# A change to a kernel

A Trainium2 kernel in raw Bass. Each change is traced through the code before it is run; then its result is given, and at the end why.

## The inputs

From the reference program:

~~~python
D_MODEL = 1024
BATCH = 1
SEQ = 128
DEPTH = 2
DEC_BATCH = 1
DEC_SEQ = 512
PAST_LEN = 128
GRID_W = 64
EPS = 1e-6
N_MOD = 6
SSD_HEADDIM = 64
SSD_HEADS = D_MODEL // SSD_HEADDIM
SSD_INNER = SSD_HEADS * SSD_HEADDIM
SSD_GROUPS = 2
SSD_STATE = 128
SSD_CONV_W = 3
SSD_CHUNK = 128
SSD_XBC = SSD_INNER + 2 * SSD_GROUPS * SSD_STATE
SC_WIDTH = D_MODEL
SC_CONV_W = 3
MIX0_IN = SSD_INNER + SSD_XBC + 2 * SSD_HEADS + 3 * SC_WIDTH
MIX0_OUT = SSD_INNER + SC_WIDTH
NA_HEAD_DIM = 64
NA_HEADS = D_MODEL // NA_HEAD_DIM
NA_INNER = NA_HEADS * NA_HEAD_DIM
NA_KH = 8
NA_KW = 16
Q_BLOCK = 128
D_FF = ((8 * D_MODEL // 3 + 255) // 256) * 256
FFN_CONV_W = 3
N_SSD_LAYERS = (DEPTH + 1) // 2
N_NA_LAYERS = DEPTH // 2
kernel_name = 'hybrid_ssd_conv_natten_prefix_dit_step'
~~~

The reference program's inputs, by name, type and shape:

~~~text
x_prompt: float32 [1, 128, 1024]
x_sample: float32 [1, 512, 1024]
state_ssd: float32 [1, 1, 2, 16, 64, 128]
cache_k: float32 [1, 1, 128, 16, 64]
cache_v: float32 [1, 1, 128, 16, 64]
c: float32 [1, 1024]
c_ctx: float32 [1024]
ada_w: float32 [2, 1024, 6144]
ada_b: float32 [2, 6144]
norm_mix_g: float32 [2, 1024]
norm_ffn_g: float32 [2, 1024]
ssd_w_in: float32 [1, 1024, 5664]
ssd_conv_w: float32 [1, 3, 1536]
ssd_conv_b: float32 [1, 1536]
ssd_dt_bias: float32 [1, 2, 16]
ssd_a_log: float32 [1, 2, 16]
ssd_d: float32 [1, 2, 16]
ssd_norm_g: float32 [1, 1024]
sc_conv_w: float32 [1, 3, 1024]
mix0_w_out: float32 [1, 2048, 1024]
na_w_qkv: float32 [1, 1024, 3072]
na_rpb: float32 [1, 16, 15, 31]
na_w_out: float32 [1, 1024, 1024]
ffn_w_gate: float32 [2, 1024, 2816]
ffn_w_up: float32 [2, 1024, 2816]
ffn_conv_w: float32 [2, 3, 2816]
ffn_w_down: float32 [2, 2816, 1024]
final_norm_g: float32 [1024]
~~~

## The kernel

This version passes the check below. Parts that the changes do not touch are left out, as marked.

~~~python
from contextlib import ExitStack, contextmanager
import concourse.bass as bass
from concourse import mybir
F32 = mybir.dt.float32
F32R = mybir.dt.float32r
I32 = mybir.dt.int32
ALU = mybir.AluOpType
ACT = mybir.ActivationFunctionType
P = 128
D = 1024
C = D // P
NCTX, NLAT = 128, 512
PAD = 4
LAT0 = NCTX + PAD
T = LAT0 + NLAT
HALF = T // 2
NB0 = HALF - LAT0
HEADS, HD, NS = 16, 64, 128
GROUPS = 2
LC = NLAT // P
NC = LC + 1
EPS = 1e-6
GRID_W = 64
ROWS = NLAT // GRID_W
QW, SPAN = 16, 32
# ... lines 26 to 30 left out
FF = 2816
FC = FF // P
FA = 12
FB = FC - FA
KINDS = 5
K_DA, K_SUM, K_DT, K_END, K_DEC = range(KINDS)
RAW, RING = 2, 4
MODS = 6
DEPTH = 2
OUT_ACT, OUT_DVE = (0, 2), (1, 3, 4)
OWN = 3
# ... lines 42 to 47 left out
MIX_SLOTS = 4 * C
OUT_SLOTS = 2 * C
QKV_SLOTS = 3 * C
NA_SLOTS = C
SLOT_IN = 0
SLOT_MIX = SLOT_IN + IN_SLOTS
SLOT_OUT = SLOT_MIX + MIX_SLOTS
FFN_SLOTS = 2 * FC + 2 * 2 * C
SLOT_FFN = [SLOT_OUT + OUT_SLOTS, SLOT_OUT + OUT_SLOTS + FFN_SLOTS + QKV_SLOTS + NA_SLOTS]
SLOT_QKV = SLOT_FFN[0] + FFN_SLOTS
SLOT_NA = SLOT_QKV + QKV_SLOTS
ALL_SLOTS = SLOT_FFN[1] + FFN_SLOTS
TILE_MIX = IN_SLOTS
TILE_OUT = TILE_MIX + MIX_SLOTS
FFN_TILES = 2 * FC + 2 * C
TILE_FFN = [TILE_OUT + C, TILE_OUT + C + FFN_TILES + QKV_SLOTS + C]
TILE_QKV = TILE_FFN[0] + FFN_TILES
TILE_NA = TILE_QKV + QKV_SLOTS
# ... lines 66 to 68 left out
R_C, R_CCTX, R_NMIX, R_NFFN, R_FIN, R_SNORM, R_CW, R_CB = 0, 8, 16, 32, 48, 56, 64, 100
R_ADAB, R_SCW = P, P + 96
R_FW = [2 * P, 3 * P]
XBC = 12
WIN = [32, 24, 8, 0]
# ... lines 74 to 78 left out
    def did(self, ins):
        ins.then_inc(self.sem, 1)
        self.n += 1
    def wait(self):
        self.eng.wait_ge(self.sem, self.base + self.n)
    def then_wait(self, ins):
        self.did(ins)
        self.wait()
    @contextmanager
    def loop(self, count, per):
        start = self.base + self.n
        with self.eng.Fori(0, count) as i:
            self.base, self.n = start + i * per, 0
            yield i
            assert self.n == per, f"steps per iteration: {self.n}"
        self.base, self.n = start + count * per, 0
def trunk(nc, x_prompt, x_sample, state_ssd, cache_k, cache_v, c, c_ctx, ada_w, ada_b, norm_mix_g, norm_ffn_g,
# ... lines 96 to 100 left out
    with ExitStack() as ctx:
# ... lines 102 to 110 left out
        act_hi = sb("act_hi", [P, C * T], F32R)
# ... lines 112 to 123 stand in the diff
        csil_w = sb("csil_w", [P, C, ADA_COLS])
# ... lines 125 to 129 left out
        mod = sb("mod", [P, DEPTH * MODS, C, 2])
        scale_a = sb("scale_a", [P, C, 2])
# ... lines 132 to 135 left out
        def at(name, off, shape, dt=F32):
            n = 4
            for s in shape[1:]:
                n *= s
            assert off + n <= arena_bytes, (name, off + n, arena_bytes)
            return nc.alloc_sbuf_tensor_at(name, shape, dt, offset=at_base + off)
# ... lines 142 to 144 left out
        AFTER = X0 + CT
        ROW = 2592
# ... lines 147 to 155 left out
        rinv = at("rinv", AFTER + ROW, [P, T])
# ... lines 157 to 159 left out
        acc = at("acc", N0, [P, T])
# ... lines 161 to 166 stand in the diff
        first += [nc.alloc_sbuf_tensor_at(f"first{5 + n}", [P, C, 2 * P], F32, offset=first_lo_at + n * 2 * C * P * 4) for n in range(2)]
        xs = at("xs", 0, [P, C * T])
        xs_lo = at("xs_lo", 0, [P, C * T], F32R)
# ... lines 170 to 204 left out
        fg = [at("fg0", FA * T * 4, [P, T + 2]), at("fg1", FA * T * 4 + ROW, [P, T + 2])]
        ft = [at("ft0", FA * T * 4 + 2 * ROW, [P, T]), at("ft1", FA * T * 4 + 3 * ROW, [P, T])]
        fe = [at("fe0", FA * T * 4 + 4 * ROW, [P, T]), at("fe1", FA * T * 4 + 5 * ROW, [P, T])]
        fa = [at("fa0", FA * T * 4 + 6 * ROW, [P, T]), at("fa1", AFTER + FA * T * 4, [P, T])]
        TQ = NLAT + NCTX
        kt = at("kt", 0, [P, C * TQ])
        qt = at("qt", C * TQ * 4, [P, C * TQ])
        vwin = at("vwin", 2 * C * TQ * 4, [P, 8 * P])
# ... lines 213 to 222 left out
        bias = na("bias", [P, 2, 3, 384])
        vs = na("vs", [P, TQ])
# ... lines 225 to 238 left out
        ps = ctx.enter_context(nc.psum_tensor("ps", [P, 8, 512], F32))
        S = {n: sem(n) for n in (
# ... lines 241 to 245 left out
            "squares_ready squares_used squares_summed roots_ready token_inverse rinv_spread scaled_ready rinv_ready pool_scaled act_high "
            "act_ready x_spilled x_reloaded wdt_loaded wdt_ready dt_summed sc_ready sums_ready group_summed "
# ... lines 248 to 254 stand in the diff
        V = lambda s: ps[:, 2 * s:2 * s + 2, 0:HALF]
# ... lines 256 to 262 stand in the diff
        def rows(dram, k0, k1, col):
            return dram.rearrange("(k p) n -> p k n", p=P)[:, k0:k1, bass.ds(col, P)]
# ... lines 265 to 268 left out
        def _(sp):
# ... lines 270 to 380 left out
            for s in range(2):
                sp.wait_ge(S[f"tile_free{s}"], TILE_QKV // 2)
            sp.dma_start(x_dram, x[:]).then_inc(S["x_spilled"], 16)
            def windows_of(h):
                return [bass.AP(tensor=tab_dram.tensor, offset=h * (DR * TABW) + r * TABW, ap=[[1, QW], [TABW, ROWS], [1, 48]])
                        for r in range(ROWS)]
            def window_load(hh, windows):
# ... lines 388 to 393 stand in the diff
            sp.dma_start(vc[:], cache_v[0, 0].rearrange("s h d -> s (h d)")).then_inc(S["caches_loaded"], 16)
# ... lines 395 to 419 left out
        def _(pool):
# ... lines 421 to 439 left out
            def norm(n):
                pool.wait_ge(S["rinv_ready"], n + 1)
                for q in range(C - OWN):
                    g.tensor_tensor(nx[:, q], x[:, (OWN + q) * T:(OWN + q + 1) * T], rinv[:], ALU.mult).then_inc(S["pool_scaled"], 1)
# ... lines 444 to 447 left out
                low(SLOT_IN, 0, s)
# ... lines 449 to 459 stand in the diff
            pool.wait_ge(S["x_spilled"], 32)
# ... lines 461 to 463 left out
            with pool.Fori(0, C) as i:
                for hh in range(2):
                    pool.wait_ge(S[f"win_loaded{hh}"], 128 * i + 128)
                    pool.wait_ge(S["bias_used"], 2 * i + hh + 1)
                    for t in range(3):
                        dst = bias[:, hh, t, 0:256].rearrange("p (k r c) -> p k r c", k=2, r=ROWS)
                        w = win[:, hh, :, TSTART[t]:TSTART[t] + SPAN].rearrange("p r (k c) -> p k r c", k=2)
                        m = masks[:, t, :].rearrange("p (k c) -> p k c", k=2).unsqueeze(2).broadcast_to([P, 2, ROWS, QW])
                        last = g.tensor_tensor(dst, w, m, ALU.add)
                    last.then_inc(S["bias_ready"], 1)
# ... lines 474 to 480 stand in the diff
        def chunk_of(buf, k, cols=slice(0, T)):
            return buf[:, k * T + cols.start:k * T + cols.stop]
# ... lines 483 to 489 stand in the diff
                    hi, lo = w_hi[:, s, k * P:k * P + P], w_lo[:, s, k * P:k * P + P]
                    start, stop = first and k == ks[0], last and k == ks[-1]
                    for h in range(2):
                        cols = slice(h * HALF, h * HALF + HALF)
                        out = ps[:, 2 * tset + h, 0:HALF]
                        t.matmul(out, hi, chunk_of(src_hi, k0 + k, cols), start=start, stop=False)
                        t.matmul(out, hi, chunk_of(src_lo, k0 + k, cols), start=False, stop=False)
# ... lines 497 to 502 stand in the diff
            def tile_free(tb, per, i, k):
# ... lines 504 to 514 stand in the diff
                    pe.wait_ge(S["mod_ready"], 1 + C)
                pe.wait_ge(S["squares_used"], C * (n + 1))
                token_sums(bank, P).then_inc(S["squares_summed"], 1)
# ... lines 518 to 522 left out
            def norm_spread(n):
                bank = 2 if n == 0 else 6
                pe.wait_ge(S["token_inverse"], n + 1)
                t.matmul(ps[:, bank + 1, 0:P], rinv_t[:, LC, 0:1].broadcast_to([P, P]), ident[:], start=True, stop=True
                         ).then_inc(S["rinv_spread"], 1)
# ... lines 528 to 535 stand in the diff
                    for b in range(2):
# ... lines 537 to 719 left out
            with pe.Fori(0, 2) as i:
                for q in range(ADA_STEPS):
                    pair, n = q // 2, q % 2
                    slot = SLOT_OUT + 4 * pair
                    if n == 0:
                        for k in range(2):
                            pe.wait_ge(S["low_split"], slot + k + 1 + 8 * i)
                            tile_free(TILE_OUT + 2 * pair, 4, i, k)
# ... lines 728 to 745 stand in the diff
# ... lines 746 to 766 left out
            def turn_out(i, k):
# ... lines 768 to 770 left out
# ... lines 771 to 781 stand in the diff
                bank = 4 + 2 * (s % 2)
# ... lines 783 to 794 stand in the diff
# ... lines 795 to 800 left out
            for s in range(2):
                pe.wait_ge(S[f"tile_free{s}"], TILE_NA // 2)
# ... lines 803 to 866 left out
# ... lines 867 to 875 stand in the diff
            token_sums(0, 0).then_inc(S["token_sums"], 1)
        @block.scalar
        def _(act):
            a = nc.scalar.activation
            st = Steps(act, S["act"])
            def split(b, i, s):
                act.wait_ge(S[f"raw_loaded{s % RAW}"], slot16(b, i, s))
                if not (isinstance(i, int) and b + s + 4 * i < RING):
                    act.wait_ge(S["slot_used"], b + s - RING + 1 + 4 * i)
                a(w_hi[:, s], raw[:, s % RAW], ACT.Copy).then_inc(S["high_split"], 1)
            def used(b, i, s):
                act.wait_ge(S["slot_used"], b + s + 1 + 4 * i)
            def square(n, src, c):
                if not (n == 0 and isinstance(c, int) and c == 0):
                    act.wait_ge(S["squares_used"], C * n + c)
                a(sq[:], src[:, bass.ds(c * T, T)], ACT.Square).then_inc(S["squares_ready"], 1)
            def root(n):
                bank = 3 if n == 0 else 7
                a(eps[:, 1:2], eps[:, 0:1], ACT.Sqrt)
                act.wait_ge(S["squares_summed"], n + 1)
                a(root_t.rearrange("p n q -> p (n q)"), ps[:, bank, P:P + 2 * NC], ACT.Sqrt, scale=1.0 / D, bias=eps[:, 0:1]
# ... lines 897 to 906 stand in the diff
                scaled(n, c)
                for lo, hi, stream in STREAMS:
                    ins = a(act_hi[:, bass.ds(c * T + lo, hi - lo)], nt[:, s, lo:hi], ACT.Identity,
                            bias=mod[:].rearrange("p m c s -> p (m c s)")[:, bass.ds((shift * C + c) * 2 + stream, 1)])
                ins.then_inc(S["act_high"], 1)
            def normed_all(n, shift):
                with act.Fori(0, OWN // 2) as i:
                    for s in range(2):
                        normed(n, 2 * i + s, s, shift)
                normed(n, OWN - 1, (OWN - 1) % 2, shift)
                for q in range(C - OWN):
                    c0 = OWN + q
                    act.wait_ge(S["pool_scaled"], (C - OWN) * (n - (n > 0)) + q + 1)
                    for lo, hi, stream in STREAMS:
                        ins = a(nx[:, q, lo:hi], nx[:, q, lo:hi], ACT.Identity, scale=scale_a[:, c0, stream:stream + 1],
# ... lines 922 to 931 stand in the diff
                a(arow[:], ps[:, bank, :], ACT.Copy).then_inc(S["row_copied"], 1)
            act.wait_ge(S["par_ready"], 1)
            a(csth[:].rearrange("p s k -> p (s k)"), par[:, R_C:R_C + 2 * C], ACT.Tanh, scale=0.5).then_inc(S["csil_tanh"], 1)
# ... lines 935 to 999 left out
                    a(F(cgs[:]), V(1), ACT.Copy).then_inc(S["tile_free1"], 1)
# ... lines 1001 to 1004 left out
                    act.wait_ge(S["tile_free0"], (TILE_MIX + 4 * j0) // 2 + 2 + 2 * i)
# ... lines 1006 to 1017 left out
            act.wait_ge(S["tile_free1"], TILE_OUT // 2)
# ... lines 1019 to 1028 left out
            def only_splits(b, count):
                with act.Fori(0, count) as i:
                    for s in range(4):
                        split(b + 4, i, s)
            def tiles_added(n, b, tb, last_slot, splits):
                def turn(i, splits):
                    for s in range(4):
                        if splits:
                            split(b + 4, i, s)
# ... lines 1038 to 1043 stand in the diff
                                a(gx[:, k], x[:, bass.ds((2 * i + k) * T, T)], ACT.Copy, scale=par[:, bass.ds(R_FIN + k + 2 * i, 1)]
                                  ).then_inc(S["gx_ready"], 1)
# ... lines 1046 to 1051 left out
            def out_turn(i, pair):
                b = SLOT_OUT + 4 + 4 * pair
                for s in range(2):
                    split(b, 2 * i, s)
# ... lines 1056 to 1064 stand in the diff
            def ffn(lay):
                b, tb = SLOT_FFN[lay], TILE_FFN[lay]
                f = lay * FC
# ... lines 1068 to 1081 stand in the diff
                    tb += 2 * nf
                    if f0 == 0:
                        only_splits(b, C // 2)
# ... lines 1085 to 1093 stand in the diff
                for h in range(2):
                    ins = a(vtok[:, 4 * h:4 * h + 4, bass.ds((4 * i + s) * P, P)],
                            ps[:, 4 + 2 * (s % 2) + h, :].rearrange("p (w n) -> p w n", w=4), ACT.Copy)
                ins.then_inc(S["v_taken"], 1)
            with act.Fori(0, 2) as i:
                for s in range(4):
                    split(SLOT_QKV + 4, i, s)
# ... lines 1101 to 1117 stand in the diff
                act.wait_ge(S["scores_taken"], 10 * i + u + 3)
# ... lines 1119 to 1153 left out
            act.dma_start(new_k[0, 0].rearrange("s h d -> s (h d)"), kc[:]).then_inc(S["k_stored"], 16)
# ... lines 1155 to 1164 stand in the diff
            a(root_t.rearrange("p n q -> p (n q)"), ps[:, 0, 0:2 * NC], ACT.Sqrt, scale=1.0 / D, bias=eps[:, 0:1]
              ).then_inc(S["token_roots"], 1)
            act.wait_ge(S["token_roots"], 2)
            for n in OUT_ACT:
                st.then_wait(a(outs[:, n, :], outs[:, n, :], ACT.Copy, scale=rinv_t[:, n, 0:1]))
# ... lines 1170 to 1172 left out
        def _(dve):
# ... lines 1174 to 1176 left out
            def used(b, i, s):
                dve.wait_ge(S["slot_used"], b + s + 1 + 4 * i)
            def bcast(ap, axis, shape):
                return ap.unsqueeze(axis).broadcast_to(shape)
# ... lines 1181 to 1197 left out
            def add_squares(n, c0):
                dve.wait_ge(S["squares_ready"], C * n + c0 + 1)
                if not (n == 0 and isinstance(c0, int) and c0 == 0):
                    dve.wait_ge(S["squares_used"], C * n + c0)
                tt(acc[:], acc[:], sq[:], ALU.add).then_inc(S["squares_used"], 1)
# ... lines 1203 to 1215 left out
            st.then_wait(ts(qf[:, 3:4], qf[:, 0:1], float(QW // 2), None, ALU.min))
            kcf, dist, ok = (qf[:, 4 + n * SPAN:4 + (n + 1) * SPAN] for n in range(3))
            for n, last_col in enumerate((31.0, 31.0, 23.0)):
                st.then_wait(ts(dist, kcf, qf[:, 1 + n:2 + n], -1.0, ALU.add, ALU.mult))
                st.then_wait(ts(dist, dist, last_col, None, ALU.add))
                st.then_wait(ts(ok, dist, 0.0, None, ALU.is_ge))
                st.then_wait(stt(masks[:, n, :], dist, float(QW - 1), ok, ALU.is_le, ALU.mult))
# ... lines 1223 to 1230 stand in the diff
            st.then_wait(tt(mod[:, 0:2].rearrange("p m c s -> p (m c) s"), ps[:, 5, 0:4 * C].rearrange("p (m s) -> p m s", s=2),
# ... lines 1232 to 1236 left out
            ins.then_inc(S["mod_ready"], 1)
            def norm_times(src, c0, s, gain):
                if gain is None:
                    for lo, hi, stream in STREAMS:
                        ins = stt(nt[:, s, lo:hi], src[:, bass.ds(c0 * T + lo, hi - lo)],
                                  scale_a[:].rearrange("p c s -> p (c s)")[:, bass.ds(2 * c0 + stream, 1)], rinv[:, lo:hi], ALU.mult, ALU.mult)
# ... lines 1243 to 1248 stand in the diff
                    for dst in (act_hi, act_lo):
                        st.did(v.tensor_copy(dst[:].rearrange("p (c t) -> p c t", c=C)[:, :, NCTX:LAT0],
                                             zeros[:].rearrange("p (c t) -> p c t", c=C)))
                if n > 1:
                    inverse(n)
                else:
                    st.wait()
# ... lines 1256 to 1429 left out
                    stt(F(zs[:]), F(zs[:]), 1.0, V(0), ALU.add, ALU.mult).then_inc(S["tile_free0"], 1)
# ... lines 1431 to 1445 left out
                    dve.wait_ge(S["tile_free1"], tb // 2 + 1 + 2 * i)
                    tt(F(gpad[:, 1:T + 1]), V(0), F(cgs[:]), ALU.mult).then_inc(S["tile_free0"], 1)
# ... lines 1448 to 1460 left out
                    tt(F(yb[:, bass.ds(j * T, T)]), V(1), F(cgs[:]), ALU.mult).then_inc(S["tile_free1"], 1)
# ... lines 1462 to 1472 left out
            def residual(slots, k, m, sec, n=None):
                dve.wait_ge(S["slot_used"], slots)
                for bank, lo, hi, col0, stream in PIECES:
                    dst = x[:, bass.ds(m * T + col0, hi - lo)]
                    gate = mod[:].rearrange("p m c s -> p (m c s)")[:, bass.ds(2 * (sec * C + m) + stream, 1)]
                    ins = stt(dst, ps[:, 2 * k + bank, lo:hi], gate, dst, ALU.mult, ALU.add)
                ins.then_inc(S[f"tile_free{k}"], 1)
# ... lines 1480 to 1514 stand in the diff
                                down(i, m)
# ... lines 1516 to 1524 left out
                    b, tb = b + 2 * C, tb + C
            def copy_out(i, k):
                m = 2 * i + k
# ... lines 1528 to 1558 stand in the diff
            dve.sem_inc(S["scores_taken"], 2)
            dve.sem_inc(S["pt_ready"], 2)
            dve.sem_inc(S["o_ready"], 2)
# ... lines 1562 to 1567 stand in the diff
            def queries(i, h):
# ... lines 1569 to 1571 left out
                v.tensor_copy(qz[hp, h, NLAT:TQ], qt[hp, bass.ds(i * TQ + NLAT, NCTX)]).then_inc(S["q_taken"], 1)
# ... lines 1573 to 1624 left out
            outputs_low(C - 1)
# ... lines 1626 to 1636 stand in the diff
            v.reciprocal(rinv_t, root_t).then_inc(S["token_roots"], 1)
            dve.wait_ge(S["token_roots"], 2)
            for n in OUT_DVE:
                ts(outs[:, n, :], outs[:, n, :], rinv_t[:, n, 0:1], None, ALU.mult).then_inc(S["out_scaled"], 1)
# ... lines 1641 to 1659 left out
~~~

## The check

Each version is built for the chip and then run in the instruction-level simulator with its race detector on. The run must end, and the outputs must be finite and agree with the reference within bounds. A version can fail by a data race, a semaphore race, a deadlock, NaN or inf, wrong values, a read of memory that it has not written, or a refusal by the build. The simulator fills memory that was never written with NaN and refuses most reads of bytes that still belong to an earlier tile.

## Change 1, to the kernel above

~~~diff
--- before.py
+++ after.py
@@ -112,12 +112,17 @@
         outs_at = -(-nc.sbuf_base // 32) * 32
         act_lo = sb("act_lo", [P, C * T], F32R)
         assert nc.sbuf_base == outs_at + C * T * 4, (nc.sbuf_base, outs_at)
+        act_both = nc.alloc_sbuf_tensor_at("act_both", [P, 2, C, T], F32R, offset=outs_at - C * T * 4)
         ident = sb("ident", [P, P])
         ones = sb("ones", [P, P])
         eps = sb("eps", [P, 2])
         zeros = sb("zeros", [P, C * PAD])
         tri_at = -(-nc.sbuf_base // 32) * 32
         tri = sb("tri", [P, 4, P])
+        pads = nc.alloc_sbuf_tensor_at("pads", [P, 2, C, PAD], F32R, offset=tri_at)
+        wsum = nc.alloc_sbuf_tensor_at("wsum", [P, FC], F32, offset=tri_at + 256)
+        gb = nc.alloc_sbuf_tensor_at("gb", [P, 2, 2], F32, offset=tri_at + 352)
+        wb = nc.alloc_sbuf_tensor_at("wb", [P, 2, 2], F32, offset=tri_at + 384)
         par = sb("par", [P, 4 * P])
         halfw = sb("halfw", [P, 48])
         csil = sb("csil", [P, C, 2])
@@ -161,6 +166,7 @@
         sq = at("sq", N0 + ROW, [P, T])
         arow = at("arow", N0 + ROW, [P, ADA_N])
         frow = at("frow", 0, [2, 2 * D])
+        spread = at("spread", 118752, [P, T])
         first_at = [2 * CT, AFTER + 4 * ROW, AFTER + 4 * ROW + 8192, AFTER + 4 * ROW + 16384,
                     (arena_bytes - 2 * D * 4) // 32 * 32]
         first = [at(f"first{n}", o, [P, C, 2 * P]) for n, o in enumerate(first_at)]
@@ -248,7 +254,7 @@
             "group_ready prep_ready xtok_ready xtok_taken ctok_ready ctok_taken rows_ready rows_exp seg_ready "
             "seg_exp m_ready hf_ready hf_taken hb_ready hb_taken y_ready cstate_ready cstate_taken cstate_stored "
             "h0_loaded gate_tanh csil_tanh sums_exp dt_exp a_exp wdt_high yb_high xin_ready conv_scaled conv_ready "
-            "conv_tanh ffn_conv ffn_gelu ffn_ready ffn_high yb_ready q_taken v_windowed v_transposed v_taken "
+            "conv_tanh scale_ready act_free ffn_mid ffn_up ffn_conv ffn_gelu ffn_ready ffn_high yb_ready q_taken v_windowed v_transposed v_taken "
             "caches_loaded kc_transposed kc_ready attn_copied scores_ready scores_taken probs_ready pt_ready "
             "pt_copied o_ready o_taken o_transposed o_high o_low win_loaded0 win_loaded1 bias_ready bias_used "
             "gx_ready gx_turned out_copied token_sums token_roots out_scaled stored k_stored dve act pool").split()}
@@ -256,7 +262,9 @@
         F = lambda a: a.rearrange("p (b n) -> p b n", b=2)
         PIECES = [(0, 0, NCTX, 0, 1), (0, LAT0, HALF, LAT0, 0), (1, 0, HALF, HALF, 0)]
         STREAMS = [(0, NCTX, 1), (LAT0, T, 0)]
-        SCALED = [0, OWN, OWN + C, 2 * OWN + C, 3 * OWN + C]
+        HALVES = [(0, NCTX + PAD // 2), (NCTX + PAD // 2, T)]
+        SCALED = [0, OWN]
+        DEFERRED = {2: (3, 4, R_NFFN), 3: (MODS, MODS + 1, R_NMIX + C), 4: (MODS + 3, MODS + 4, R_NFFN + C)}
         block = ctx.enter_context(nc.Block())
         def slot16(b, i, s):
             return 16 * ((b + s) // RAW + 1) + 16 * (4 // RAW) * i
@@ -388,6 +396,7 @@
                 for r in range(ROWS):
                     sp.dma_start(win[QW * r:QW * r + QW, hh], windows[r]).then_inc(S[f"win_loaded{hh}"], 16)
             sp.wait_ge(S["act_ready"], 4 * C)
+            sp.wait_ge(S["squares_summed"], 4)
             sp.wait_ge(S["x_spilled"], 32)
             sp.wait_ge(S["table_stored"], 16)
             sp.dma_start(kc[:], cache_k[0, 0].rearrange("s h d -> s (h d)")).then_inc(S["caches_loaded"], 16)
@@ -449,11 +458,9 @@
             with pool.Fori(0, SLOT_FFN[0] // 4) as i:
                 for s in range(4):
                     low(SLOT_IN + 4, i, s)
-            norm(2)
             with pool.Fori(0, (SLOT_QKV - SLOT_FFN[0]) // 4) as i:
                 for s in range(4):
                     low(SLOT_FFN[0] + 4, i, s)
-            norm(3)
             with pool.Fori(0, (SLOT_NA - SLOT_QKV) // 4 - 1) as i:
                 for s in range(4):
                     low(SLOT_QKV + 4, i, s)
@@ -474,7 +481,6 @@
             with pool.Fori(0, NA_SLOTS // 4) as i:
                 for s in range(4):
                     low(SLOT_NA + 4, i, s)
-            norm(4)
             with pool.Fori(0, (ALL_SLOTS - SLOT_FFN[1]) // 4 - 1) as i:
                 for s in range(4):
                     low(SLOT_FFN[1] + 4, i, s)
@@ -483,7 +489,7 @@
         @block.tensor
         def _(pe):
             t = nc.tensor
-            def half_slot(tset, s, ks, src_hi, src_lo, first, last, k0=0, before=None):
+            def half_slot(tset, s, ks, src_hi, src_lo, first, last, k0=0, before=None, frees=False):
                 for k in ks:
                     if before is not None:
                         pe.wait_ge(S[before[0]], before[1] + k)
@@ -497,6 +503,8 @@
                     for h in range(2):
                         cols = slice(h * HALF, h * HALF + HALF)
                         mm = t.matmul(ps[:, 2 * tset + h, 0:HALF], lo, chunk_of(src_hi, k0 + k, cols), start=False, stop=stop)
+                    if frees and not stop:
+                        mm.then_inc(S["act_free"], 1)
                 return mm
             def slot_ready(b, i, s):
                 pe.wait_ge(S["low_split"], b + s + 1 + 4 * i)
@@ -504,11 +512,17 @@
                 n = tb + k
                 if not (isinstance(i, int) and n + per * i < 2):
                     pe.wait_ge(S[f"tile_free{k % 2}"], n // 2 + (per // 2) * i)
-            def whole_tile(b, i, s, tb, per, k, norm=None):
+            def whole_tile(b, i, s, tb, per, k, norm=None, frees=False, between=None):
                 slot_ready(b, i, s)
                 tile_free(tb, per, i, k)
-                before = ("act_ready", C * norm + 1) if norm is not None and s == 0 else None
-                half_slot(k % 2, s, range(C), act_hi, act_lo, True, True, before=before).then_inc(S["slot_used"], 1)
+                before = ("act_ready", C * norm + 1) if norm is not None else None
+                if between is None:
+                    mm = half_slot(k % 2, s, range(C), act_hi, act_lo, True, True, before=before, frees=frees)
+                else:
+                    half_slot(k % 2, s, range(C // 2), act_hi, act_lo, True, False, before=before)
+                    between()
+                    mm = half_slot(k % 2, s, range(C // 2, C), act_hi, act_lo, False, True, before=before)
+                mm.then_inc(S["slot_used"], 1)
             def norm_stats(n):
                 bank = 3 if n == 0 else 7
                 if n == 1:
@@ -528,8 +542,13 @@
                 for q in range(LC):
                     mm = t.matmul(ps[:, bank, q * P:q * P + P], rinv_t[:, q, 0:1].broadcast_to([P, P]), ident[:], start=True, stop=True)
                 mm.then_inc(S["rinv_spread"], 1)
-            def act_ready(n):
-                pe.wait_ge(S["act_ready"], n)
+            def first_tiles(n, b, tb, after=None):
+                for s in range(4):
+                    whole_tile(b, 0, s, tb, 4, s, norm=n if s == 0 else None, between=(lambda: norm_spread(n)) if s == 1 else None)
+                    if s == 0:
+                        norm_stats(n)
+                    if after is not None:
+                        after(s)
             def ada_step(bank, step, q):
                 pe.wait_ge(S["ada_loaded"], 16 * step + 16)
                 for k in range(2):
@@ -728,18 +747,21 @@
                             half_slot(k, k, range(C), act_hi, yb_lo, True, False, before=("yb_ready", 1)).then_inc(S["slot_used"], 1)
                             ada_step(5, ADA_STEPS * C + 2 * pair + k + ADA_STEPS * i, 2 * pair + k)
                     pe.wait_ge(S["low_split"], slot + 2 + n + 1 + 8 * i)
-                    half_slot(n, 2 + n, range(C // 2), act_lo, xs_lo, False, False, before=("act_ready", C + 1))
+                    half_slot(n, 2 + n, range(C // 2), act_lo, xs_lo, False, False, before=("act_ready", C + 1), frees=n == 1)
                     if q == ADA_STEPS - 2:
                         pe.wait_ge(S["row_copied"], C + 1 + i)
                         pe.wait_ge(S["mod_ready"], 1 + C + i)
                         ada_columns(4, 0)
-                    half_slot(n, 2 + n, range(C // 2, C), act_lo, xs_lo, False, True, before=("act_ready", C + 1)).then_inc(S["slot_used"], 1)
+                    half_slot(n, 2 + n, range(C // 2, C), act_lo, xs_lo, False, True, before=("act_ready", C + 1), frees=n == 1
+                              ).then_inc(S["slot_used"], 1)
             def ffn(lay):
                 b, tb, ready = SLOT_FFN[lay], TILE_FFN[lay], lay * FC
                 for f0, nf in FPARTS:
-                    with pe.Fori(0, nf // 2) as i:
+                    if f0 == 0:
+                        first_tiles((2, 4)[lay], b, tb)
+                    with pe.Fori(1 if f0 == 0 else 0, nf // 2) as i:
                         for s in range(4):
-                            whole_tile(b, i, s, tb, 4, s, norm=(2, 4)[lay] if f0 == 0 else None)
+                            whole_tile(b, i, s, tb, 4, s)
                     b, tb, ready = b + 2 * nf, tb + 2 * nf, ready + nf
                     def down_tile(i, m, between=None):
                         k = m % 2
@@ -771,11 +793,7 @@
                 for n in range(LC):
                     t.transpose(ps[:, 4 + k, n * P:n * P + P], gx[:, k, LAT0 + n * P:LAT0 + n * P + P], ident[:])
                 t.transpose(ps[:, 6 + k, 0:P], gx[:, k, 0:NCTX], ident[:]).then_inc(S["gx_turned"], 1)
-            norm_stats(2)
-            norm_spread(2)
             ffn(0)
-            norm_stats(3)
-            norm_spread(3)
             def v_windows(i, s):
                 pe.wait_ge(S["v_windowed"], 4 * i + s + 1)
                 pe.wait_ge(S["v_taken"], 4 * i + s + 1)
@@ -783,12 +801,13 @@
                 for w in range(8):
                     mm = t.transpose(ps[:, bank + w // 4, (w % 4) * P:(w % 4) * P + P], vwin[:, w * P:w * P + P], ident[:])
                 mm.then_inc(S["v_transposed"], 1)
-            with pe.Fori(0, 2) as i:
-                for s in range(4):
-                    whole_tile(SLOT_QKV, i, s, TILE_QKV, 4, s, norm=3)
-                    if s > 0:
-                        v_windows(i, s - 1)
-                v_windows(i, 3)
+            first_tiles(3, SLOT_QKV, TILE_QKV, after=lambda s: v_windows(0, s - 1) if s > 0 else None)
+            v_windows(0, 3)
+            for s in range(4):
+                whole_tile(SLOT_QKV, 1, s, TILE_QKV, 4, s)
+                if s > 0:
+                    v_windows(1, s - 1)
+            v_windows(1, 3)
             pe.wait_ge(S["caches_loaded"], 32)
             pe.wait_ge(S["v_taken"], 2 + C)
             for n in range(C):
@@ -867,9 +886,7 @@
             pe.wait_ge(S["o_low"], C + 1)
             for part in range(2):
                 for s in range(4):
-                    whole_tile(SLOT_NA + 4 * part, 0, s, TILE_NA + 4 * part, 4, s)
-            norm_stats(4)
-            norm_spread(4)
+                    whole_tile(SLOT_NA + 4 * part, 0, s, TILE_NA + 4 * part, 4, s, frees=4 * part + s == C - 1)
             ffn(1)
             pe.wait_ge(S["squares_used"], 6 * C)
             pe.wait_ge(S["tile_free0"], (TILE_FFN[1] + FFN_TILES) // 2)
@@ -897,10 +914,18 @@
                   ).then_inc(S["roots_ready"], 1)
             def inverse(n):
                 bank = 2 if n == 0 else 6
+                dst = spread if n in DEFERRED else rinv
                 act.wait_ge(S["rinv_spread"], 2 * n + 1)
-                a(rinv[:, 0:NCTX], ps[:, bank + 1, 0:P], ACT.Copy)
+                a(dst[:, 0:NCTX], ps[:, bank + 1, 0:P], ACT.Copy)
                 act.wait_ge(S["rinv_spread"], 2 * n + 2)
-                a(rinv[:, LAT0:T], ps[:, bank, :], ACT.Copy).then_inc(S["rinv_ready"], 1)
+                a(dst[:, LAT0:T], ps[:, bank, :], ACT.Copy).then_inc(S["rinv_ready"], 1)
+            def scaled_high(n, c):
+                if isinstance(c, int) and c == 0 or not isinstance(c, int):
+                    act.wait_ge(S["scale_ready"], n - 1)
+                for lo, hi, stream in STREAMS:
+                    ins = a(act_hi[:, bass.ds(c * T + lo, hi - lo)], x[:, bass.ds(c * T + lo, hi - lo)], ACT.Copy,
+                            scale=scale_a[:].rearrange("p c s -> p (c s)")[:, bass.ds(2 * c + stream, 1)])
+                ins.then_inc(S["act_high"], 1)
             def scaled(n, c):
                 act.wait_ge(S["scaled_ready"], SCALED[n] + 1 + c)
             def normed(n, c, s, shift):
@@ -922,10 +947,9 @@
                                 bias=mod[:, shift, c0, stream:stream + 1])
                     st.then_wait(ins)
                     a(act_hi[:, c0 * T:c0 * T + T], nx[:, q], ACT.Copy).then_inc(S["act_high"], 1)
-            def norm(n, shift):
+            def late_inverse(n):
                 root(n)
                 inverse(n)
-                normed_all(n, shift)
             def copy_row(bank, steps, squared):
                 act.wait_ge(S["ada_used"], steps)
                 act.wait_ge(S["squares_used"], squared)
@@ -1038,6 +1062,8 @@
                         if s in last_slot:
                             k = last_slot.index(s)
                             act.wait_ge(S[f"tile_free{k}"], tb // 2 + 1 + i)
+                            if n == 3:
+                                scaled_high(n, 2 * i + k)
                             square(n, x, 2 * i + k)
                             if n == 5:
                                 act.wait_ge(S["gx_turned"], 2 * i + k + 1)
@@ -1056,9 +1082,16 @@
                 if pair == 1:
                     copy_row(5, ADA_STEPS * (C + 1) + ADA_STEPS * i, 2 * C + 2 + 4 * i)
                 for k in range(2):
+                    m = 2 * pair + k + 4 * i
                     split(b, 2 * i, 2 + k)
+                    if m == C - 2:
+                        act.wait_ge(S["slot_used"], SLOT_OUT + OUT_SLOTS - 2)
+                        for c0 in range(C - 2):
+                            scaled_high(2, c0)
                     act.wait_ge(S[f"tile_free{k}"], TILE_OUT // 2 + pair + 1 + 2 * i)
-                    square(2, x, 2 * pair + k + 4 * i)
+                    if m >= C - 2:
+                        scaled_high(2, m)
+                    square(2, x, m)
             for i in range(2):
                 for pair in range(2):
                     out_turn(i, pair)
@@ -1068,14 +1101,16 @@
                 for f0, nf in FPARTS:
                     with act.Fori(0, nf // 2) as i:
                         for k in range(2):
-                            used(b, i, 2 * k)
+                            n = f + f0 + k + 1 + 2 * i
+                            act.wait_ge(S["tile_free0"], (tb + 2 * k) // 2 + 1 + 2 * i)
                             w1 = par[:, bass.ds(R_FW[lay] + FC + f0 + k + 2 * i, 1)]
-                            a(F(ft[k][:]), V(0), ACT.Copy, scale=w1)
-                            a(F(fg[k][:, 1:T + 1]), V(0), ACT.Copy).then_inc(S["tile_free0"], 1)
+                            a(ft[k][:], fg[k][:, 1:T + 1], ACT.Copy, scale=w1).then_inc(S["ffn_mid"], 1)
                             split(b + 4, i, 2 * k)
-                            act.wait_ge(S["ffn_conv"], f + f0 + k + 1 + 2 * i)
-                            a(fe[k][:], ft[k][:], ACT.Gelu_apprx_tanh).then_inc(S["ffn_gelu"], 1)
-                            act.wait_ge(S["tile_free1"], (tb + 2 * k) // 2 + 1 + 2 * i)
+                            act.wait_ge(S["ffn_conv"], n)
+                            for stream, (lo, hi) in enumerate(HALVES):
+                                ins = a(fe[k][:, lo:hi], ft[k][:, lo:hi], ACT.Gelu_apprx_tanh, bias=gb[:, k, stream:stream + 1])
+                            ins.then_inc(S["ffn_gelu"], 1)
+                            act.wait_ge(S["ffn_up"], n)
                             a(f_hi[:, bass.ds((2 * i + k) * T, T)], fa[k][:], ACT.Copy).then_inc(S["ffn_high"], 1)
                             split(b + 4, i, 2 * k + 1)
                     b += 2 * nf
@@ -1085,9 +1120,9 @@
                     else:
                         tiles_added(3 + 2 * lay, b, tb, [1, 3], b + 2 * C < ALL_SLOTS)
                     b, tb = b + 2 * C, tb + C
-            norm(2, 3)
+            late_inverse(2)
             ffn(0)
-            norm(3, MODS)
+            late_inverse(3)
             act.sem_inc(S["v_taken"], 2)
             def v_taken(i, s):
                 act.wait_ge(S["v_transposed"], 4 * i + s + 1)
@@ -1101,17 +1136,7 @@
                     v_taken(i, s)
             act.wait_ge(S["kc_transposed"], 1)
             a(kct[:].rearrange("p (b n) -> p b n", b=2), ps[:, 4:6, :], ACT.Copy).then_inc(S["kc_ready"], 1)
-            only_splits(SLOT_QKV + C, 2)
-            with act.Fori(0, 2) as i:
-                for s in range(4):
-                    used(SLOT_QKV + 2 * C, i, s)
-                    q0 = (4 * i + s) * TQ
-                    scale = HD ** -0.5
-                    a(qt[:, bass.ds(q0 + NLAT, NCTX)], ps[:, 2 * (s % 2), 0:NCTX], ACT.Copy, scale=scale)
-                    a(qt[:, bass.ds(q0, NB0)], ps[:, 2 * (s % 2), LAT0:HALF], ACT.Copy, scale=scale)
-                    a(qt[:, bass.ds(q0 + NB0, HALF)], ps[:, 2 * (s % 2) + 1, 0:HALF], ACT.Copy, scale=scale
-                      ).then_inc(S[f"tile_free{s % 2}"], 1)
-                    split(SLOT_QKV + 2 * C + 4, i, s)
+            only_splits(SLOT_QKV + C, 4)
             act.sem_inc(S["probs_ready"], 2)
             act.sem_inc(S["pt_copied"], 2)
             def probs(i, u):
@@ -1155,10 +1180,17 @@
             act.wait_ge(S["k_stored"], 32)
             for part in range(2):
                 for s in range(4):
+                    m = 4 * part + s
                     split(SLOT_NA + 4 * part + 4, 0, s)
-                    act.wait_ge(S[f"tile_free{s % 2}"], (TILE_NA + 4 * part + s) // 2 + 1)
-                    square(4, x, 4 * part + s)
-            norm(4, MODS + 3)
+                    if m == C - 1:
+                        for c0 in range(C - 1):
+                            act.wait_ge(S["act_free"], 4 * (C - 1) + c0 + 1)
+                            scaled_high(4, c0)
+                    act.wait_ge(S[f"tile_free{s % 2}"], (TILE_NA + m) // 2 + 1)
+                    if m == C - 1:
+                        scaled_high(4, m)
+                    square(4, x, m)
+            late_inverse(4)
             ffn(1)
             a(eps[:, 1:2], eps[:, 0:1], ACT.Sqrt)
             act.wait_ge(S["token_sums"], 1)
@@ -1223,8 +1255,11 @@
                 ins = ts(masks[:, n, :], masks[:, n, :], 1.0, BIG, ALU.subtract, ALU.mult)
                 st.did(ins)
             def inverse(n):
-                st.did(v.memset(rinv[:, NCTX:LAT0], 0.0))
+                if n not in DEFERRED:
+                    st.did(v.memset(rinv[:, NCTX:LAT0], 0.0))
                 dve.wait_ge(S["roots_ready"], n + 1)
+                if n in DEFERRED:
+                    st.then_wait(v.memset(spread[:, NCTX:LAT0], -1.0))
                 v.reciprocal(rinv_t, root_t).then_inc(S["token_inverse"], 1)
             inverse(0)
             dve.wait_ge(S["first_turned"], C // 2)
@@ -1243,6 +1278,21 @@
                 else:
                     ins = stt(nt[:, s], src[:, bass.ds(c0 * T, T)], par[:, bass.ds(gain + c0, 1)], rinv[:], ALU.mult, ALU.mult)
                 ins.then_inc(S["scaled_ready"], 1)
+            def deferred_start(n):
+                shift, sec, gain = DEFERRED[n]
+                stt(scale_a[:], mod[:, sec], 1.0, bcast(par[:, gain:gain + C], 2, [P, C, 2]), ALU.add, ALU.mult).then_inc(S["scale_ready"], 1)
+                st.then_wait(v.memset(pads[:].bitcast(F32), 0.0))
+                st.then_wait(v.tensor_copy(pads[:, 0, :, 0:PAD:PAD - 1], mod[:, shift]))
+                st.then_wait(tt(pads[:, 1, :, 0:PAD:PAD - 1], mod[:, shift], pads[:, 0, :, 0:PAD:PAD - 1], ALU.subtract))
+            def deferred_low(n, c):
+                dve.wait_ge(S["act_high"], C * n + 1 + c)
+                if isinstance(c, int):
+                    v.tensor_copy(act_both[:, :, c, NCTX:LAT0], pads[:, :, c, :])
+                for lo, hi, stream in STREAMS:
+                    cols = bass.ds(c * T + lo, hi - lo)
+                    ins = stt(act_lo[:, cols], x[:, cols], scale_a[:].rearrange("p c s -> p (c s)")[:, bass.ds(2 * c + stream, 1)],
+                              act_hi[:, cols], ALU.mult, ALU.subtract)
+                ins.then_inc(S["act_ready"], 1)
             def norm_start(n, sec=None, gain=None):
                 if sec is not None:
                     st.did(stt(scale_a[:], mod[:, sec], 1.0, bcast(par[:, gain:gain + C], 2, [P, C, 2]), ALU.add, ALU.mult))
@@ -1480,35 +1530,61 @@
                 if n is not None:
                     add_squares(n, m)
             dve.wait_ge(S["x_reloaded"], 16)
-            with dve.Fori(0, 2) as i:
+            deferred_start(2)
+            for i in range(2):
                 for pair in range(2):
                     if pair == 1:
                         dve.wait_ge(S["mod_turned"], C + 1 + i)
                         modulation((SECS - 2) * C + C * i, ps[:, 4, 0:2 * C])
                     for k in range(2):
-                        residual(SLOT_OUT + 4 * pair + 3 + k + 8 * i, k, 2 * pair + k + 4 * i, 2, 2)
+                        m = 2 * pair + k + 4 * i
+                        residual(SLOT_OUT + 4 * pair + 3 + k + 8 * i, k, m, 2, 2 if m < C - 1 else None)
+                        if m == C - 2:
+                            for c0 in range(C - 1):
+                                dve.wait_ge(S["act_free"], 3 * (C - 1) + c0 + 1)
+                                deferred_low(2, c0)
+            deferred_low(2, C - 1)
+            add_squares(2, C - 1)
             def ffn(lay):
                 b, tb, f = SLOT_FFN[lay], TILE_FFN[lay], lay * FC
-                for k in range(2):
-                    st.did(v.memset(fg[k][:, 0:1], 0.0))
-                    st.did(v.memset(fg[k][:, T + 1:T + 2], 0.0))
+                st.then_wait(tt(wsum[:], par[:, R_FW[lay]:R_FW[lay] + FC], par[:, R_FW[lay] + FC:R_FW[lay] + 2 * FC], ALU.add))
+                st.did(stt(wsum[:], wsum[:], -1.0, par[:, R_FW[lay] + 2 * FC:R_FW[lay] + 3 * FC], ALU.mult, ALU.subtract))
+                inverse((2, 4)[lay])
                 new_sum()
+                dve.wait_ge(S["rinv_ready"], (3, 5)[lay])
                 for f0, nf in FPARTS:
-                    with st.loop(nf // 2, 2) as i:
+                    with st.loop(nf // 2, 6) as i:
                         for k in range(2):
                             n = f + f0 + k + 1 + 2 * i
+                            edges = fg[k][:, NCTX + 1:LAT0 + 1:PAD - 1]
+                            used(b, i, 2 * k)
+                            tt(F(fg[k][:, 1:T + 1]), V(0), F(spread[:]), ALU.mult).then_inc(S["tile_free0"], 1)
                             dve.wait_ge(S["tile_free0"], (tb + 2 * k) // 2 + 1 + 2 * i)
+                            st.did(v.tensor_copy(fg[k][:, 0:T + 2:T + 1], edges))
+                            st.then_wait(ts(gb[:, k, :], edges, wsum[:, bass.ds(f0 + k + 2 * i, 1)], None, ALU.mult))
+                            dve.wait_ge(S["ffn_mid"], n)
                             w = R_FW[lay] + f0 + k + 2 * i
                             conv(par, w, w + 2 * FC, T, fg[k], ft[k]).then_inc(S["ffn_conv"], 1)
                             used(b, i, 2 * k + 1)
                             dve.wait_ge(S["ffn_gelu"], n)
-                            tt(F(fa[k][:]), V(1), F(fe[k][:]), ALU.mult).then_inc(S["tile_free1"], 1)
+                            tt(F(ft[k][:]), V(1), F(spread[:]), ALU.mult).then_inc(S["tile_free1"], 1)
+                            dve.wait_ge(S["tile_free1"], (tb + 2 * k) // 2 + 1 + 2 * i)
+                            for lo, hi, stream in ((0, NCTX + PAD // 2, NCTX), (NCTX + PAD // 2, T, LAT0 - 1)):
+                                ins = stt(fa[k][:, lo:hi], ft[k][:, lo:hi], ft[k][:, stream:stream + 1], fe[k][:, lo:hi], ALU.subtract, ALU.mult)
+                            ins.then_inc(S["ffn_up"], 1)
                             dve.wait_ge(S["ffn_high"], n)
                             cols = bass.ds((2 * i + k) * T, T)
                             tt(f_lo[:, cols], fa[k][:], f_hi[:, cols], ALU.subtract).then_inc(S["ffn_ready"], 1)
                     b, tb = b + 2 * nf, tb + 2 * nf
                     def down(i, m):
-                        residual(b + 2 * m + 2 + 4 * i, m % 2, 2 * i + m, lay * MODS + 5, 3 + 2 * lay if f0 > 0 else None)
+                        stats = 3 + 2 * lay if f0 > 0 else None
+                        residual(b + 2 * m + 2 + 4 * i, m % 2, 2 * i + m, lay * MODS + 5, stats if stats != 3 else None)
+                        if stats == 3:
+                            deferred_low(3, 2 * i + m)
+                            add_squares(3, 2 * i + m)
+                    if f0 > 0 and lay == 0:
+                        deferred_start(3)
+                        st.then_wait(v.tensor_copy(act_both[:, :, :, NCTX:LAT0], pads[:]))
                     if f0 == 0 or lay == 0:
                         with dve.Fori(0, C // 2) as i:
                             for m in range(2):
@@ -1528,31 +1604,41 @@
                 dve.wait_ge(S["gx_turned"], m + 3)
                 v.tensor_copy(outs[:, 0:LC, bass.ds(m * P, P)], ps[:, 4 + k, :].rearrange("p (c n) -> p c n", c=LC))
                 v.tensor_copy(outs[:, LC, bass.ds(m * P, P)], ps[:, 6 + k, 0:P]).then_inc(S["out_copied"], 1)
-            norm_start(2, 4, R_NFFN)
-            norm(2, x, act_hi, act_lo, shift=3)
             ffn(0)
-            norm_start(3, MODS + 1, R_NMIX + C)
-            norm(3, x, act_hi, act_lo, shift=MODS)
-            def reversed_tokens(dst, off, k):
-                v.tensor_copy(dst[:, bass.ds(off, HALF)], ps[:, 2 * k + 1, HALF - 1::-1][:, 0:HALF])
-                v.tensor_copy(dst[:, bass.ds(off + HALF, NB0)], ps[:, 2 * k, HALF - 1:LAT0 - 1:-1])
-                return v.tensor_copy(dst[:, bass.ds(off + NLAT, NCTX)], ps[:, 2 * k, 0:NCTX])
+            inverse(3)
+            def take(k, dst, off, lat, pieces):
+                v.tensor_copy(wb[:, k, :], ps[:, 2 * k, NCTX:LAT0:PAD - 1])
+                for bank, lo, hi, col0, at_ in pieces:
+                    src, by = ps[:, 2 * k + bank, lo:hi], spread[:, col0:col0 + hi - lo]
+                    if lat and bank + lo > 0:
+                        src, by = ps[:, 2 * k + bank, hi - 1::-1][:, 0:hi - lo], spread[:, col0 + hi - lo - 1:col0 - 1:-1]
+                    ins = tt(dst[:, bass.ds(off + at_, hi - lo)], src, by, ALU.mult)
+                ins.then_inc(S[f"tile_free{k}"], 1)
+            REVERSED = [(1, 0, HALF, HALF, 0), (0, LAT0, HALF, LAT0, HALF), (0, 0, NCTX, 0, NLAT)]
+            FORWARD = [(0, LAT0, HALF, LAT0, 0), (1, 0, HALF, HALF, NB0), (0, 0, NCTX, 0, NLAT)]
             dve.wait_ge(S["x_spilled"], 32)
+            dve.wait_ge(S["rinv_ready"], 4)
             with dve.Fori(0, 2) as i:
                 for s in range(4):
+                    k = s % 2
                     used(SLOT_QKV, i, s)
-                    reversed_tokens(vs, 0, s % 2).then_inc(S[f"tile_free{s % 2}"], 1)
-                    dve.wait_ge(S[f"tile_free{s % 2}"], (TILE_QKV + s) // 2 + 1 + 2 * i)
+                    take(k, vs, 0, True, REVERSED)
+                    dve.wait_ge(S[f"tile_free{k}"], (TILE_QKV + s) // 2 + 1 + 2 * i)
                     dve.wait_ge(S["v_taken"], 4 * i + s + 2)
                     flat = vs[:, 0:NLAT]
                     windows = bass.AP(tensor=flat.tensor, offset=flat.offset, ap=[flat.ap[0], [8, 7], [GRID_W, ROWS], [1, QW]])
-                    v.tensor_copy(vwin[:, 0:7 * P].rearrange("p (w r c) -> p w r c", w=7, r=ROWS), windows)
-                    v.tensor_copy(vwin[:, 7 * P:8 * P], vs[:, NLAT:TQ]).then_inc(S["v_windowed"], 1)
+                    ts(vwin[:, 0:7 * P].rearrange("p (w r c) -> p w r c", w=7, r=ROWS), windows, wb[:, k, 1:2], None, ALU.add)
+                    ts(vwin[:, 7 * P:8 * P], vs[:, NLAT:TQ], wb[:, k, 0:1], None, ALU.add).then_inc(S["v_windowed"], 1)
                     dve.wait_ge(S["v_windowed"], 4 * i + s + 1)
             with dve.Fori(0, 2) as i:
                 for s in range(4):
+                    k, off = s % 2, (4 * i + s) * TQ
                     used(SLOT_QKV + C, i, s)
-                    reversed_tokens(kt, (4 * i + s) * TQ, s % 2).then_inc(S[f"tile_free{s % 2}"], 1)
+                    take(k, kt, off, True, REVERSED)
+                    dve.wait_ge(S[f"tile_free{k}"], (TILE_QKV + C + s) // 2 + 1 + 2 * i)
+                    for lo, hi, stream in ((0, NLAT, 1), (NLAT, TQ, 0)):
+                        cols = bass.ds(off + lo, hi - lo)
+                        ts(kt[:, cols], kt[:, cols], wb[:, k, stream:stream + 1], None, ALU.add)
             dve.wait_ge(S["x_spilled"], 32)
             v.memset(bias[:].rearrange("p h t n -> p (h t) n")[:, :, 256:384], 0.0).then_inc(S["attn_copied"], 1)
             dve.sem_inc(S["bias_used"], 2)
@@ -1562,6 +1648,16 @@
             dve.sem_inc(S["o_taken"], 2)
             dve.sem_inc(S["o_low"], 1)
             st.then_wait(v.memset(qz[:], 0.0))
+            with st.loop(2, 8) as i:
+                for s in range(4):
+                    k, off = s % 2, (4 * i + s) * TQ
+                    used(SLOT_QKV + 2 * C, i, s)
+                    take(k, qt, off, False, FORWARD)
+                    dve.wait_ge(S[f"tile_free{k}"], (TILE_QKV + 2 * C + s) // 2 + 1 + 2 * i)
+                    for lo, hi, stream in ((0, NLAT, 1), (NLAT, TQ, 0)):
+                        cols = bass.ds(off + lo, hi - lo)
+                        st.did(ts(qt[:, cols], qt[:, cols], wb[:, k, stream:stream + 1], HD ** -0.5, ALU.add, ALU.mult))
+            st.wait()
             for s in range(2):
                 dve.wait_ge(S[f"tile_free{s}"], TILE_NA // 2)
             dve.wait_ge(S["kc_ready"], 1)
@@ -1626,11 +1722,14 @@
             dve.wait_ge(S["x_reloaded"], 32)
             dve.wait_ge(S["k_stored"], 32)
             new_sum()
-            for part in range(2):
-                for s in range(4):
-                    residual(SLOT_NA + 4 * part + s + 1, s % 2, 4 * part + s, MODS + 2, 4)
-            norm_start(4, MODS + 4, R_NFFN + C)
-            norm(4, x, act_hi, act_lo, shift=MODS + 3)
+            deferred_start(4)
+            for m in range(C):
+                residual(SLOT_NA + m + 1, m % 2, m, MODS + 2, 4 if m < C - 1 else None)
+                if m == C - 2:
+                    for c0 in range(C - 1):
+                        deferred_low(4, c0)
+            deferred_low(4, C - 1)
+            add_squares(4, C - 1)
             ffn(1)
             dve.wait_ge(S["out_copied"], C + 2)
             dve.wait_ge(S["token_roots"], 1)
~~~

### Trace

1. Hunks in order.
- Buffers: `act_both` over `act_hi`+`act_lo`; `pads`, `wsum`, `gb`, `wb` over `tri`; `spread` at arena 118752.
- Semaphores: `scale_ready`, `act_free`, `ffn_mid`, `ffn_up`. Constants: `HALVES`, `DEFERRED`; `SCALED` is shortened.
- SP gets a wait `squares_summed >= 4`. Pool loses norms 2 to 4.
- PE: `frees` and `between` are added, with `first_tiles`. Statistics of norms 2 to 4 move inside the first tiles.
- ACT: `scaled_high` and `late_inverse` are new, the FFN middle tap and gelu are rewritten, and the q copies leave.
- DVE: `deferred_start`, `deferred_low`, the FFN with `spread` and edge columns, and `take` for v, k and q.

2. Addresses. C*T*4 = 8*644*4 = 20608 = 32*644, so `act_hi` ends where `act_lo` starts, and `act_both[:, 0]` is the high half, `[:, 1]` the low. In `tri` (2048 bytes), `pads` takes 0..256, `wsum` 256..344, `gb` 352..368 and `wb` 384..400. They do not overlap one another. Other uses of `tri_at` and the arena's owners near 118752 are left out, so nothing can be concluded about them.

3. Does `act_free` count right? In the output projection only n == 1 frees. The first half has four k with stop False, giving 4 increments; the second has four with the last stopped, giving 3. That is 7 a tile. The loop advances 8 slots per i and 4 per pair, so there are 4 such tiles and 28 increments. DVE waits `3 * (C - 1) + c0 + 1` = 22..28, which is exactly the last tile's seven. The NA projection frees only in tile 7, giving 29..35, and ACT waits `4 * (C - 1) + c0 + 1` = 29..35. The counts agree. Each increment sits on the last matmul that reads chunk k, and MATMULs complete in order by the Trainium skill's TensorE page.

4. Can `scaled_high(2, c0)` overwrite `act_hi` while it is read? In the projection `act_hi` belongs to the yb slots; the last pair's yb slots are numbers 13 and 14 of 16. ACT waits `SLOT_OUT + OUT_SLOTS - 2` = 14 past the start. The later slots 15 and 16 read `act_lo` and `xs_lo`. The x chunks 0..5 were awaited through `tile_free` before their squares; 6 and 7 come after their own wait. This closes.

5. Is there a cycle at m = 6? DVE does residual 6, then `add_squares(2, 6)`, which needs ACT's square 6, after `scaled_high(2, 6)`. ACT needs slot 14 (fed by yb and `tile_free` of tiles 4 and 5) and `scale_ready >= 1`, issued before the loop. DVE then runs deferred_low 0..6 against `act_high >= 17..23`, all issued by then. Deferred_low(2, 7) waits for 24, given after `tile_free1` of tile 7. No cycle. For n = 4, ACT's m = 7 turn needs 35 from PE's last tile, whose `tile_free` was given by residual 5; DVE at m = 6 waits for it while PE does not wait on DVE. This also proceeds.

6. FFN start. PE: tile 0 waits `act_ready` 17+k, then the statistics wait `squares_used` 24 from `add_squares(2, C - 1)`. ACT's root follows, DVE's `inverse(2)` issues `token_inverse`, and PE spreads between the halves of tile 1. Tile 2 needs `tile_free0`, which DVE gives after `rinv_ready >= 3`. Each party reaches its step. The spread writes banks 6 and 7, while the tiles are in banks 0..3. `spread[:, NCTX:LAT0] = -1.0` is waited for by `then_wait` before `token_inverse`. The `wsum` write has `st.did` and is covered by that same wait.

7. The FFN loop. DVE issues 1 + 1 `st` steps per k plus whatever `conv` takes. The loop was 2 per turn before, with one `conv` per k, so `conv` accounts for 1 per k. Now it is 3 per k, 6 per turn, which matches `st.loop(nf // 2, 6)`. `ffn_mid` orders ACT's `ft` write before `conv`; `ffn_gelu` orders the gelu read before the new `ft` write. ACT reads `fa` after `ffn_up`. In the q loop, 2 steps for each of 4 tiles makes 8, as declared.

8. For n = 3, `act_both[:, :, :, NCTX:LAT0]` is written after the DVE loop has waited `used` for every up tile, so PE no longer reads those columns. `deferred_low` then takes its chunk after `act_high` 25+c. ACT writes `act_hi` of a chunk after its `tile_free`. The ordering holds.

9. Now the values of the deferred shift. The true activation is x*scale*rinv + shift, so the tile must be U*rinv + W·shift. W·shift is obtained from the pad columns. Which pad column holds which stream? `STREAMS = [(0, NCTX, 1), (LAT0, T, 0)]`: context columns use index 1 of `mod`, latent columns index 0. `PIECES` agrees (columns 0..NCTX have stream 1), and so does `bias=mod[...(shift * C + c) * 2 + stream]`.

10. The writer is `pads[:, 0, :, 0:PAD:PAD - 1]` = `mod[:, shift]`. The slice 0:4:3 names pads 0 and 3, so pad 0 (column 128) receives mod index 0, the latent shift, and pad 3 (column 131) receives index 1, the context shift. The low part follows the same order.

11. The readers:
- `gb[:, k, :]` comes from `edges` = fg 129 and 132, that is columns 128 and 131. `HALVES[0]` = (0, 130), the context half, takes `gb[..., 0]`, from column 128.
- The up product subtracts `ft[NCTX]` (column 128) for 0..130 and `ft[LAT0 - 1]` (column 131) for the latent half.
- The conv's outside neighbours: context column 127 sees column 128, latent 132 sees 131; `fg[0]` gets column 128's value, `fg[T + 1]` column 131's.
- In v, k and q, `wb[0]` is column 128 and `wb[1]` is column 131; latent tokens `(0, NLAT, 1)` take `wb[1]`, context takes `wb[0]`.

Every reader expects column 128 to be context and 131 latent. The writer stores the opposite.

12. Does anything swap it back? `act_both[:, :, c, NCTX:LAT0]` copies `pads[:, :, c, :]` in the same order, and `edges` has a positive step. The scale goes with `2 * c + stream`, the right stream. So only the shifts are exchanged: context tokens get the latent W·shift and the reverse, in both FFNs and the q, k, v projections. `csil` has two columns, and R_C and R_CCTX are separate inputs, c and c_ctx, so the shifts differ by an amount of their own size. The result is finite.

13. Remaining points. PSUM operands: each `tt` and `stt` added has one PSUM input at most (`V(0)` with `spread`). The new SP wait for `squares_summed >= 4` is met at n = 3, in the first QKV tile, with no dependence on the caches.

14. Weighing. The counts, cycles and hazards traced close, leaving hidden aliases of `tri` and `spread` open. The stream order in `pads` is met on every schedule and damages most of the outputs. The forecast is a run that ends with finite outputs that disagree with the reference.

Verdict before the run: it gives wrong values (chance of passing: 8 in 100).

### Result

The version read memory that it had not written, or went out of bounds.

~~~text
RuntimeError: Attempt to read data for sbuf tensor act_hi (id: 9) accessed memory that's potentially conflicting with
  - act_both_49 (line 115, 
~~~

## Trying a fix

The message refuses a read of `act_hi` because bytes in it still belong to `act_both_49`, allocated on the quoted line 115; the rest is cut. Step 2 proved equal addresses, but equal addresses do not transfer ownership. `deferred_low` copies `pads` into columns `NCTX:LAT0` through `act_both`; `half_slot` then multiplies by chunks of `act_hi` and `act_lo`, which include those columns. The copy before `deferred_low(3, ...)` makes the same slip. Writer and reader must use the same tensor, so each copy becomes one write to `act_hi` and one to `act_lo`, and the alias goes. Steps 10 to 12 hold as well: `mod` index 0 is latent, yet lands in pad 0, which every reader takes as context. Swapping it at the one writer mends all readers.

~~~diff
--- before.py
+++ after.py
@@ -113,5 +113,4 @@
         act_lo = sb("act_lo", [P, C * T], F32R)
         assert nc.sbuf_base == outs_at + C * T * 4, (nc.sbuf_base, outs_at)
-        act_both = nc.alloc_sbuf_tensor_at("act_both", [P, 2, C, T], F32R, offset=outs_at - C * T * 4)
         ident = sb("ident", [P, P])
         ones = sb("ones", [P, P])
@@ -1283,10 +1282,13 @@
                 stt(scale_a[:], mod[:, sec], 1.0, bcast(par[:, gain:gain + C], 2, [P, C, 2]), ALU.add, ALU.mult).then_inc(S["scale_ready"], 1)
                 st.then_wait(v.memset(pads[:].bitcast(F32), 0.0))
-                st.then_wait(v.tensor_copy(pads[:, 0, :, 0:PAD:PAD - 1], mod[:, shift]))
-                st.then_wait(tt(pads[:, 1, :, 0:PAD:PAD - 1], mod[:, shift], pads[:, 0, :, 0:PAD:PAD - 1], ALU.subtract))
+                for col, stream in ((0, 1), (PAD - 1, 0)):
+                    moved = mod[:, shift, :, stream:stream + 1]
+                    st.then_wait(v.tensor_copy(pads[:, 0, :, col:col + 1], moved))
+                    st.then_wait(tt(pads[:, 1, :, col:col + 1], moved, pads[:, 0, :, col:col + 1], ALU.subtract))
             def deferred_low(n, c):
                 dve.wait_ge(S["act_high"], C * n + 1 + c)
                 if isinstance(c, int):
-                    v.tensor_copy(act_both[:, :, c, NCTX:LAT0], pads[:, :, c, :])
+                    for half, dst in enumerate((act_hi, act_lo)):
+                        v.tensor_copy(dst[:, c * T + NCTX:c * T + LAT0], pads[:, half, c, :])
                 for lo, hi, stream in STREAMS:
                     cols = bass.ds(c * T + lo, hi - lo)
@@ -1585,5 +1587,6 @@
                     if f0 > 0 and lay == 0:
                         deferred_start(3)
-                        st.then_wait(v.tensor_copy(act_both[:, :, :, NCTX:LAT0], pads[:]))
+                        for half, dst in enumerate((act_hi, act_lo)):
+                            st.then_wait(v.tensor_copy(dst[:].rearrange("p (c t) -> p c t", c=C)[:, :, NCTX:LAT0], pads[:, half]))
                     if f0 == 0 or lay == 0:
                         with dve.Fori(0, C // 2) as i:
~~~

The pad columns now belong to the tensors that the matmuls read, and pad 0 carries the context shift, pad 3 the latent one. The added `st` steps stand outside `st.loop`, so no per-turn count changes, and `act_ready` still follows both pad copies. The remaining risk is a fault that the early stop hid: the left-out owners of `tri_at` and of arena offset 118752, or a race in the FFN or attention part. A pass is more likely than not. Chance of passing: 72 in 100.

The patched version passed the check.

The run confirms that the patched version builds, ends and agrees with the reference; it was not run on a chip. For `act_both` the patch only quiets the check: the same bytes get the copies, with the single copy over both halves given up. The new stream order in `pads` mends a real fault, but no run tested either part alone. The extra `st.then_wait` between the two final pad copies orders more than needed.

## Why change 1 failed

The deciding rule comes from the check and the message: the simulator refuses most reads, under one tensor's name, of bytes last written under another's. The message as printed names no instruction, so it is only likely that the reader is a PE matmul of `first_tiles(2, ...)`; the `stt` in `deferred_low` leaves the pad columns out. Before the change, `for dst in (act_hi, act_lo)` wrote the pads under the names that are read. The offsets put both names on the same bytes, and `act_ready` follows the pad copy, so only the checker objects; from the exchanged shifts a chip would have suffered.

The trace in hindsight. Step 2 fell short: it took equal addresses as enough and did not ask under which name the bytes are next read. Step 8 met the second write, `act_both[:, :, :, NCTX:LAT0]`, and closed on ordering alone. Step 14 then left only the aliases of `tri` and `spread` open, and so forecast a run that ends with finite, wrong outputs; the version did fail, but by a refused read.

Steps 9 to 12 found a real second fault, which the patched version mends at the one writer. No run shows its effect on the outputs; the refusal came first. The counts in steps 3, 5 and 7 (7 a tile, 28 and 35, 6 and 8 steps) hold on recount.

To carry over. When a change adds an overlapping tensor to write two buffers at once, check for each byte written through it the name under which it is next read, besides address and order.
